# A change to a kernel

A Trainium2 kernel in raw Bass. Each change is traced through the code before it is run; then its result is given, and at the end why.

## The inputs

From the reference program:

~~~python
D_MODEL = 2048
BATCH = 1
SEQ = 256
DEPTH = 1
MIX_WIDTH = D_MODEL
CONV_WIDTH = MIX_WIDTH // 2
CONV_GROUPS = 8
CONV_K = 3
ATTN_WIDTH = MIX_WIDTH - CONV_WIDTH
N_DIFF_HEADS = 8
DIFF_DK = ATTN_WIDTH // N_DIFF_HEADS // 2
DIFF_DV = 2 * DIFF_DK
FFN_DIM = 5632
Q_BLOCK = 128
EPS = 1e-6
IN_COLS = 3 * CONV_WIDTH + 3 * ATTN_WIDTH
kernel_name = "hybrid_conv_diffattn_macaron_block"
_drawn_inputs = setup_inputs
def setup_inputs(seed: int = 0) -> dict:
    key = jax.random.key(seed)
    ks = jax.random.split(key, 20)
    f32 = jnp.float32
    def w(k, shape, fan_in):
        return jax.random.normal(k, shape, f32) * fan_in ** -0.5
    def gain(k, shape):
        return 1.0 + 0.05 * jax.random.normal(k, shape, f32)
    return {
        "x": jax.random.normal(ks[0], (BATCH, SEQ, D_MODEL), f32),
        "ffn1_norm": gain(ks[1], (DEPTH, D_MODEL)),
        "ffn1_w_gate": w(ks[2], (DEPTH, D_MODEL, FFN_DIM), D_MODEL),
        "ffn1_w_up": w(ks[3], (DEPTH, D_MODEL, FFN_DIM), D_MODEL),
        "ffn1_w_down": w(ks[4], (DEPTH, FFN_DIM, D_MODEL), FFN_DIM),
        "mix_norm": gain(ks[5], (DEPTH, D_MODEL)),
        "w_in": w(ks[6], (DEPTH, D_MODEL, IN_COLS), D_MODEL),
        "conv_w": w(ks[7], (DEPTH, CONV_K, CONV_WIDTH), CONV_K),
        "lambda_q1": 0.1 * jax.random.normal(ks[8], (DEPTH, DIFF_DK), f32),
        "lambda_k1": 0.1 * jax.random.normal(ks[9], (DEPTH, DIFF_DK), f32),
        "lambda_q2": 0.1 * jax.random.normal(ks[10], (DEPTH, DIFF_DK), f32),
        "lambda_k2": 0.1 * jax.random.normal(ks[11], (DEPTH, DIFF_DK), f32),
        "subln_w": gain(ks[12], (DEPTH, DIFF_DV)),
        "w_out": w(ks[13], (DEPTH, MIX_WIDTH, D_MODEL), MIX_WIDTH),
        "ffn2_norm": gain(ks[14], (DEPTH, D_MODEL)),
        "ffn2_w_gate": w(ks[15], (DEPTH, D_MODEL, FFN_DIM), D_MODEL),
        "ffn2_w_up": w(ks[16], (DEPTH, D_MODEL, FFN_DIM), D_MODEL),
        "ffn2_w_down": w(ks[17], (DEPTH, FFN_DIM, D_MODEL), FFN_DIM),
        "final_norm": gain(ks[18], (D_MODEL,)),
    }
def setup_inputs(seed=0):
    import zlib
    import numpy as np
    out = dict(_drawn_inputs(seed))
    spreads = {}
    factors = {'lambda_k1': 8.0, 'lambda_q2': 8.0, 'subln_w': 2.925, 'ffn2_norm': 3.661}
    for name, (base, spread) in spreads.items():
        noise = np.random.default_rng([zlib.crc32(name.encode()), seed]).standard_normal(out[name].shape)
        drawn = base * np.exp(spread * noise) if base else spread * noise
        out[name] = __import__('jax').numpy.asarray(drawn.astype(out[name].dtype))
    for name, factor in factors.items():
        out[name] = (out[name] * factor).astype(out[name].dtype)
    return out
~~~

## The kernel

This version passes the check below. Parts that the changes do not touch are left out, as marked.

~~~python
import concourse.bass as bass
from concourse import mybir
from contextlib import ExitStack
F32 = mybir.dt.float32
F32R = mybir.dt.float32r
I32 = mybir.dt.int32
ALU = mybir.AluOpType
ACT = mybir.ActivationFunctionType
P = 128
QUADS = 4
MOVED = 16 * QUADS * QUADS
D = 2048
SEQ = 256
TT = SEQ // P
FFN = 5632
HEADS = 8
DV = 128
DK = 64
KD = D // P
KF = FFN // P
W = 512
KC = 2
RING = 4
CD = KD // KC
CF = KF // KC
GROUPS = FFN // W
XG = D // W
BT = W // P
HALF = 1024
J = HALF // W
HJ = W // DV
# ... lines 32 to 41 left out
PAIRED = {Q: K, V: B}
# ... lines 43 to 47 left out
G, U, P1, P2, P3, P4, P5, P6, P7 = "G", "U", "P1", "P2", "P3", "P4", "P5", "P6", "P7"
# ... lines 49 to 71 left out
def forms_of(ffn, c):
    n, m = problems(ffn, c), problems(ffn, c + 1)
    out = []
    rest = [(c, p, q) for p in (P2, P4) for q in range(n)]
    chain = [(c + 1, p, q) for p in CHAIN for q in range(m)]
    after = LAST_AFTER if c == FIRST else CHAIN_AFTER.get((n, m), ())
    late = [(c, p, 0) for p in LATE] if (ffn, c) in LATE_AFTER else []
    more = [(c, p, 0) for p in MORE] if (ffn, c) in MORE_AFTER else []
    for kind, extra, after in ((G, rest + late, REST_AFTER.get(n, ()) + LATE_AFTER.get((ffn, c), ())),
                               (U, chain + more, after + MORE_AFTER.get((ffn, c), ()))):
# ... lines 82 to 92 left out
def mix_unit(u):
    if u in PAIRED:
        return (0, P1, 1, P5, 2, P3, 3, P6, 4, P7, P2, P4, 5)
# ... lines 96 to 100 left out
def skipped_chunks(u):
    return CD - len([k for k in mix_unit(u) if k not in CHAIN + (P2, P4)])
# ... lines 103 to 110 left out
def out_unit(g):
    if g == OUT_PAIR:
        return (0, P1, 1, P5, 2, P3, 3, P6, 4, P7, P2, 5, P4)
    return tuple(range(CD - out_skipped(g)))
def out_skipped(g):
    return 2 if g in (OUT_PAIR, OUT_PAIR + 1) else 0
def out_last(g):
    return out_unit(g)[-1]
# ... lines 119 to 126 stand in the diff
CH_FFN2 = CH_OUT + len(OUT_FORMS)
CH_END = CH_FFN2 + FORMS[1]
BLOCK_FORMS = {ch + f for ffn, ch in enumerate((CH_FFN1, CH_FFN2)) for f in range(FORMS[ffn]) if FFN_ORDER[ffn][f][1] not in (G, U)}
BLOCK_FORMS |= {CH_MIX + f for f, (_, _, k) in enumerate(MIX_ORDER) if k in CHAIN + (P2, P4)}
BLOCK_FORMS |= {CH_OUT + f for f, (_, k) in enumerate(OUT_FORMS) if k in CHAIN + (P2, P4)}
FORM_OF_RAW = [f for f in range(CH_END) if f not in BLOCK_FORMS]
RAW_OF = {f: m for m, f in enumerate(FORM_OF_RAW)}
# ... lines 134 to 156 left out
PR_DOWN1 = PR_FFN1 + GROUPS
PR_MIX = PR_DOWN1 + XG // 2
PR_OUT = PR_MIX + 3 * J
PR_FFN2 = PR_OUT + XG // 2
PR_DOWN2 = PR_FFN2 + GROUPS
TURNED_XM = 2 * XG
TURNED_X2 = TURNED_XM + 2 + HEADS
TB_X1 = 0
TB_XM = TB_X1 + 2 * XG
TB_HEAD = TB_XM + 2 * XG
TB_X2 = TB_HEAD + HEADS
# ... lines 168 to 176 left out
def hybrid_block(nc, x_in, wg1, wu1, wd1, w_in, w_out, wg2, wu2, wd2, gf, columns, lambdas, out):
    ctx = ExitStack()
    with ctx:
# ... lines 180 to 252 left out
        turn_in = sb("turn_in", [P, TT, W])
# ... lines 254 to 315 left out
        bank = [ctx.enter_context(nc.psum_tensor(f"bank{i}", [P, W], F32)) for i in range(8)]
        T_LOW, T_HIGH = (4, 5), (6, 7)
# ... lines 318 to 342 left out
        x_stored = sem("x_stored")
# ... lines 344 to 348 left out
        drained = [sem("drained_first"), sem("drained_second")]
        turned = sem("turned")
        turned_hi = sem("turned_hi")
        turned_lo = sem("turned_lo")
        squares_ready = sem("squares_ready")
# ... lines 354 to 356 left out
        block_turned = sem("block_turned")
        block_moved = sem("block_moved")
# ... lines 359 to 363 left out
        x_saved = sem("x_saved")
# ... lines 365 to 395 left out
        def _(sp):
            def load(f, w, pair, col):
# ... lines 398 to 400 left out
                src = w[0].rearrange("(k p) n -> p k n", p=P)[:, KC * pair:KC * pair + KC, bass.ds(col, W)]
                sp.dma_start(raw[m % RING][:], src).then_inc(raw_loaded[m % RING], 16)
            def load_x(g, rows=x_in[0]):
                src = rows.rearrange("(t p) n -> p t n", p=P)[:, :, g * W:(g + 1) * W]
                sp.dma_start(x[:, :, g * W:(g + 1) * W], src).then_inc(x_loaded[g], 16)
            def load_block(to, loaded, src_of, pair):
                w, col = src_of
                src = w[0].rearrange("(k p) n -> p k n", p=P)[:, KC * pair:KC * pair + KC, col:col + W]
                sp.dma_start(to[:], src).then_inc(loaded, 16)
# ... lines 410 to 418 left out
            def feed_mix(j, u):
                for k in mix_unit(u):
# ... lines 421 to 428 left out
                    if u == K and k == 4:
                        sp.wait_ge(lo_ready, CH_MIX + MIX_AT[j, Q, P4] + 1)
# ... lines 431 to 433 left out
                    if u == X and j + 1 < J:
                        if k == 1:
                            sp.wait_ge(lo_ready, CH_MIX + MIX_AT[j, V, P4] + 1)
# ... lines 437 to 441 left out
            def feed(ch, ffn, wg, wu, wd):
# ... lines 443 to 446 left out
                def block_free(c, p, q):
                    if c == FIRST:
                        sp.wait_ge(lo_ready, ch + AT[ffn, c - 2, P4, 1] + 1)
                        sp.wait_ge(chunk_used, ch + AT[ffn, c - 2, P7, 1] + 1)
                    elif c == LAST:
                        sp.wait_ge(chunk_used, ch + AT[ffn, FIRST, G, 0])
                        if q == 0:
                            sp.wait_ge(lo_ready, ch + AT[ffn, FIRST, {P7: L7, P4: L4}[p], 0] + 1)
# ... lines 455 to 475 left out
                def load_late_b12(c):
                    if c == FIRST:
                        sp.wait_ge(chunk_used, ch + AT[ffn, FIRST, G, 0])
                    else:
                        sp.wait_ge(lo_ready, ch + AT[ffn, LAST, P4, 0] + 1)
                    load_block(first_late_b12, late_b12_loaded, ups(c), problem_chunks(c, problems(ffn, c))[0])
                def load_late_b22(c):
                    if c == FIRST:
                        sp.wait_ge(chunk_used, ch + AT[ffn, GROUPS - 1, P4, 0] + 1)
# ... lines 485 to 517 left out
                for c in range(ROUNDS):
# ... lines 519 to 547 left out
                    elif n == 1 and m == 2:
                        load_b12(c + 1, 0)
                        sp.wait_ge(squares_ready, XG)
                        sp.wait_ge(turned, 2 * XG)
# ... lines 552 to 577 left out
                        up(c, 3)
                        up(c, 4)
                        up(c, 5)
                    elif m:
                        up(c, 1)
# ... lines 583 to 588 stand in the diff
                        load_b12(c + 1, 1)
                        up(c, 2)
                        load_b22(c + 1, 0)
                        load_b22(c + 1, 1)
                        up(c, 3)
# ... lines 594 to 599 left out
                    else:
                        for k in range(1, plain_chunks(ffn, c)):
# ... lines 602 to 611 left out
                            if ch == CH_FFN1 and c == LAST and k == 11:
                                sp.wait_ge(kept_added, 2)
                                sp.wait_ge(chunk_used, ch + AT[ffn, LAST, P4, 1] + 1)
# ... lines 615 to 619 left out
                    if c + 1 < ROUNDS:
                        last = plain_chunks(ffn, c + 1) - 1
                        for k in range(last):
# ... lines 623 to 638 left out
                            if c + 1 == FIRST and k == 7:
                                sp.wait_ge(lo_ready, ch + AT[ffn, FIRST, P4, 0] + 1)
# ... lines 641 to 651 left out
            def first_chunk(w):
                src = w[0].rearrange("(k p) n -> p k n", p=P)
# ... lines 654 to 656 left out
                sp.dma_start(raw[0][:, 0], src[:, 0, 0:W]).then_inc(half_loaded, 16)
                sp.dma_start(x[:, :, h:W], rows[:, :, h:W]).then_inc(x_loaded[0], 16)
                sp.dma_start(raw[0][:, 1], src[:, 1, 0:W]).then_inc(raw_loaded[0], 16)
# ... lines 660 to 689 left out
            for t in range(TT):
                for g in (1, 0, 3):
                    sp.wait_ge(scaled[g % 2], (t * XG + g) // 2 + 1)
                    cs = slice(g * W, (g + 1) * W)
                    sp.dma_start(out[0, t * P:(t + 1) * P, cs], x[:, t, cs]).then_inc(stored, 16)
            sp.wait_ge(stored, 16 * XG * TT)
        @block.tensor
        def _(pe):
# ... lines 698 to 739 left out
            def drained_before(second, pair):
                if pair > 0:
                    pe.wait_ge(drained[second], pair * TT)
            def mark_written(f, ffn, first):
                if ffn:
                    pe.wait_ge(squares_ready, 3 * XG)
# ... lines 746 to 849 left out
            def mix_product(j, u, p):
# ... lines 851 to 853 left out
                if p == P1:
                    pe.wait_ge(drained[1], (PR_MIX + 3 * j + u // 2) * TT)
# ... lines 856 to 859 left out
                if p == P3:
# ... lines 861 to 869 left out
                if p == P4:
                    product(f, 1, a_hi[1][1], a_lo[1][1])
            def first_unit():
                for kk in range(KC):
# ... lines 874 to 878 left out
                    if kk == 0:
                        pe.wait_ge(turned_lo, TB_X1 + 1)
# ... lines 881 to 886 left out
            def banks_free(pair, second):
                if not (isinstance(pair, int) and pair == 0):
                    pe.wait_ge(drained[second], pair * TT)
            def turn(src, banks, t, done):
                for b in range(2):
                    for kk in range(2):
                        blk = 2 * b + kk
                        mm = pe.transpose(bank[banks[b]][:, kk * SEQ + t * P:kk * SEQ + (t + 1) * P],
# ... lines 895 to 905 stand in the diff
                    pe.wait_ge(x_half if b == 0 else x_loaded[0], 16)
                for kk in range(2):
                    for t in range(TT):
                        mm = pe.transpose(bank[banks[b]][:, kk * SEQ + t * P:kk * SEQ + (t + 1) * P],
                                          x[:, t, g * W + (2 * b + kk) * P:g * W + (2 * b + kk + 1) * P], ident[:])
                mm.then_inc(turned, 1)
            def turn_x(g):
                if g >= 2:
                    pe.wait_ge(turned_lo, TB_X1 + 2 * (g - 1))
# ... lines 915 to 917 left out
            def feed_round(ch, pr, ffn, tbx, c, start=False, early=None):
                for g, kind, k in forms_of(ffn, c):
# ... lines 920 to 928 left out
                    second = kind == U
                    last = plain_chunks(ffn, c) - 1
                    if k == 0 and problems(ffn, c) and not second:
                        pe.wait_ge(snapped, snaps_before(ffn, c) + 4)
                    if k == 0 and not problems(ffn, c):
                        drained_before(second, pr + c - (c > 0))
# ... lines 935 to 942 left out
                    if c == 0 and kind == G:
                        pe.wait_ge(turned_lo, tbx + k + 1)
                    if ffn and c == LAST and second and k > last - RING + 1:
                        continue
                    if ffn and c == LAST and second and k == last - RING + 1:
                        for t in range(TT):
                            for kk in range(k, last + 1):
                                pe.wait_ge(lo_ready, ch + AT[ffn, c, kind, kk] + 1)
                                chunk(ch + AT[ffn, c, kind, kk], ffn, c, second, kk, opens=False, ends=(kk == last), tiles=(t,))
# ... lines 952 to 997 left out
            def scores(hb, h, j):
                if h == 0:
                    pe.wait_ge(part_moved, MOVED * (3 * j + 2))
# ... lines 1001 to 1004 left out
                for c in range(2):
                    cs = slice(c * DK, (c + 1) * DK)
# ... lines 1007 to 1016 left out
            def head_out(hb, h, pair):
                pe.wait_ge(attn_copied, hb + h + 1)
                if h == 0:
                    pe.wait_ge(drained[0], (pair + 2) * TT)
# ... lines 1021 to 1025 left out
            def turn_head(hb, tb, h):
                pe.wait_ge(heads_scaled, hb + h + 1)
                pe.wait_ge(turned_lo, tb + h)
                for t in range(TT):
                    mm = pe.transpose(bank[4][:, t * P:(t + 1) * P], head[:, t], ident[:])
                mm.then_inc(turned, 1)
# ... lines 1032 to 1039 left out
            def turn_gated(j):
                for t in range(TT):
                    pe.wait_ge(drained[1], (PR_MIX + 3 * j + 2) * TT + t + 1)
                    turn(part_s[C], (5, 6), t, conv_turned)
            for j, u, k in MIX_ORDER:
                pair, hb, tb = PR_MIX + 3 * j, HJ * j, TB_HEAD + HJ * j
                if k in CHAIN + (P2, P4):
# ... lines 1047 to 1050 left out
                elif k == 0:
                    banks_free(pair + u // 2, u % 2)
                if u == Q and k == 0:
                    pe.wait_ge(turned_lo, TB_XM + 2 * (XG - 1))
                if u == Q and skipped_chunks(u) + k >= CD - 2:
# ... lines 1056 to 1062 stand in the diff
                    s = CD * (u - B) + step
                    for h in range(HJ):
                        if s == 5 * h + 5:
                            head_out(hb, h, pair)
                        if s == 5 * h + 8:
                            turn_head(hb, tb, h)
# ... lines 1069 to 1072 left out
            def ready(k):
                if k in (0, 2, 3):
                    pe.wait_ge(turned_lo, TB_X2 - (HJ, 0, HJ // 2, 0)[k])
                if k == 4:
                    pe.wait_ge(conv_lo, 1)
                if k == 6:
# ... lines 1079 to 1085 stand in the diff
                m = RAW_OF[f]
                act.wait_ge(raw_loaded[m % RING], ring_count(m))
                if f >= RING:
                    act.wait_ge(chunk_used, f - RING + 1)
                act.activation(w_hi[f % RING][:], raw[m % RING][:], ACT.Copy).then_inc(hi_ready, 1)
            def high_product(f, ffn, c, p, q):
# ... lines 1092 to 1094 left out
                elif p == P3:
# ... lines 1096 to 1098 left out
                else:
                    act.wait_ge(summed[q], SUMS * n + {P5: 1, P6: 2, P7: 3, P4: 4}[p])
# ... lines 1101 to 1117 left out
            def high_mix(f):
                j, u, p = MIX_ORDER[f] if f < MIX_FORMS else (J, Q, f - MIX_FORMS)
                if p not in CHAIN + (P2, P4):
# ... lines 1121 to 1125 left out
                elif p == P3:
# ... lines 1127 to 1129 left out
                else:
                    act.wait_ge(summed[0], SUMS * n + {P5: 1, P6: 2, P7: 3, P4: 4}[p])
                act.wait_ge(chunk_used, CH_MIX + f - RING + 1)
                act.activation(w_hi[(CH_MIX + f) % RING][:], mix_form_in(p), ACT.Copy).then_inc(hi_ready, 1)
            def keep_part(j, u, p):
                second = PAIRED[u]
# ... lines 1136 to 1145 left out
            def split_x(tb, banks, gain, hi, k0, halves=range(2), whole=None):
                for b in halves:
                    act.wait_ge(turned, tb + b + 1)
# ... lines 1149 to 1159 left out
            def split_hidden(hid, c):
                act.wait_ge(hid_moved[hid // GROUPS], MOVED * (c + 1))
# ... lines 1162 to 1172 left out
            def scale_last(t):
                act.wait_ge(x_saved, 3 * XG + 1 + t)
                act.wait_ge(rstd_ready, 4 + t)
                for g in range(0, XG, 2):
                    cs = slice(g * W, (g + 1) * W)
                    act.activation(x[:, t, cs], x[:, t, cs], ACT.Copy, scale=rstd[:, t:t + 1]).then_inc(scaled[0], 1)
                act.wait_ge(scaled[0], (t + 1) * XG // 2)
                act.dma_start(out[0, t * P:(t + 1) * P, cs], x[:, t, cs]).then_inc(stored, 16)
            def squares(src, q, waits, junk, last=False):
                if not (isinstance(q, int) and q == 0):
                    act.wait_ge(sums_taken, q)
                for t in range(TT):
                    waits(t)
                    a = act.activation(junk[t], src[:, t], ACT.Square, accum_out=sq[:, t:t + 1])
                    if last:
                        a.then_inc(last_squares, 1)
                        act.wait_ge(last_squares, t + 1)
                        act.wait_ge(sums_scaled, 1)
                        act.activation(orstd[:, t:t + 1], sq[:, t:t + 1], ACT.Sqrt, bias=ssum[:, t:t + 1], scale=1.0 / D)\
                           .then_inc(last_roots, 1)
                        scale_last(t)
                if not last:
                    a.then_inc(squares_ready, 1)
            def unit_done(ch_end, pair, second, t):
                if t == 0:
                    act.wait_ge(upper_done, pair * 2 + second + 1)
                else:
                    act.wait_ge(chunk_used, ch_end)
            def feed_round(ch, pr, ffn, norm, c, start=False, early=None):
                n, m, nx = problems(ffn, c), problems(ffn, c + 1), c + 1
                q0, r = (XG, 3 * XG)[ffn], (0, 2 * XG)[ffn]
                def squared(g):
                    squares(turn_in, q0 + g, lambda t: act.wait_ge(drained[g % 2], (pr + GROUPS + g // 2) * TT + t + 1),
                            (bank[4][:], bank[5][:]), last=(ffn == 1 and g == XG - 1))
                def gated(t):
                    unit_done(ch + AT[ffn, c, G, plain_chunks(ffn, c) - 1] + 1, pr + c, 0, t)
                    act.activation(gate[:, t], bank[4 * (c % 2) + t][:], ACT.Silu, scale=rstd[:, t:t + 1]).then_inc(drained[0], 1)
                def free_before(second):
                    if pr + c > 0:
                        act.wait_ge(drained[second], (pr + c) * TT)
# ... lines 1213 to 1228 left out
                for i, (g, kind, k) in enumerate(ahead_of(ffn, c)):
# ... lines 1230 to 1246 left out
                    if c == 0:
                        if at == (1, P1, 0):
                            split_tokens(1, 0, token_use(ffn, 1, 0) + 1)
                        if at == (0, U, 2):
                            act.wait_ge(rstd_ready, norm)
                            if pr > 0:
                                act.wait_ge(drained[1], pr * TT)
# ... lines 1254 to 1368 left out
            def split_last(tb, r):
                act.wait_ge(gcol_ready, r + XG)
                split_x(tb, T_HIGH, gcol, xT_hi, BT * (XG - 1))
            def split_block(r, g):
                act.wait_ge(gcol_ready, r + g + 1)
                act.wait_ge(block_moved, MOVED * (r * (XG - 1) // XG + g + 1))
# ... lines 1375 to 1379 left out
            def high_out(f):
                p = OUT_FORMS[f][1] if f < len(OUT_FORMS) else None
                if p not in CHAIN + (P2, P4):
# ... lines 1383 to 1386 left out
                elif p == P3:
# ... lines 1388 to 1390 left out
                else:
                    act.wait_ge(summed[0], SUMS * OUT_GROUPS_BEFORE + {P5: 1, P6: 2, P7: 3, P4: 4}[p])
                act.wait_ge(chunk_used, CH_OUT + f - RING + 1)
                act.activation(w_hi[(CH_OUT + f) % RING][:], out_form_in(p), ACT.Copy).then_inc(hi_ready, 1)
            def project(pr, q, r, early):
                for f, (g, k) in enumerate(OUT_FORMS):
                    high_out(f + RING)
                    if g == 0:
                        early(k)
                    if (g, k) in OUT_BLOCK_AT:
                        split_block(r, OUT_BLOCK_AT[g, k])
# ... lines 1402 to 1408 stand in the diff
                    act.wait_ge(conv_turned, 2 * j + b + 1)
                    act.activation(upad[:, 2 * b:2 * b + 2, 2:SEQ + 2], bank[5 + b][:].rearrange("p (a n) -> p a n", a=2),
                                   ACT.Copy).then_inc(conv_copied, 1)
            def split_conv(j):
                act.wait_ge(conv_ready, j + 1)
# ... lines 1414 to 1432 left out
            for f, (j, u, k) in enumerate(MIX_ORDER):
                pair, hb, tb = PR_MIX + 3 * j, HJ * j, TB_HEAD + HJ * j
# ... lines 1435 to 1438 left out
                if u == C and k == CD - 1:
                    for t in range(TT):
                        unit_done(CH_MIX + MIX_AT[j, u, k] + 1, pair + u // 2, u % 2, t)
                        act.activation(part_s[u][:, t], bank[2 * (u % 2) + t][:], ACT.Copy,
                                       scale=rstd[:, t:t + 1]).then_inc(drained[u % 2], 1)
                for step in mix_steps(u, k) if k not in CHAIN + (P2, P4) else ():
                    s = CD * (u - B) + step
                    for h in range(HJ):
# ... lines 1447 to 1453 left out
                        if s == 5 * h + 8:
                            act.wait_ge(turned, TURNED_XM + 2 + hb + h + 1)
# ... lines 1456 to 1470 left out
                if u == V and k == 2:
                    act.wait_ge(part_moved, MOVED * (3 * j + 1))
# ... lines 1473 to 1486 left out
        def _(dve):
            steps = Steps(dve, vector_step)
            link = steps.link
            def low(f, src=None):
                dve.wait_ge(hi_ready, f + 1)
                if src is None:
                    src = raw[RAW_OF[f] % RING]
# ... lines 1494 to 1516 left out
            def mix_tokens(ch):
                dve.wait_ge(turned_lo, TB_XM + 2)
# ... lines 1519 to 1521 left out
            def out_tokens():
                tiles = slice(OUT_TILES, OUT_TILES + 2 * KC)
                dve.wait_ge(chunk_used, CH_MIX + MIX_AT[J - 1, V, P7] + 1)
                dve.wait_ge(turned_lo, TB_HEAD + HJ)
# ... lines 1526 to 1534 left out
            def token_blocks(c, q, ch, ffn):
                s = sums_of_tokens(c, q)[0]
                k = KC * problem_chunks(c, q)[0]
                if c < GROUPS:
                    dve.wait_ge(turned_lo, (TB_X1, TB_X2)[ffn] + 2 * XG)
                    if ffn == 0:
                        dve.sem_inc(token_sums[q], 1)
# ... lines 1542 to 1569 left out
            def split_x(tb, banks, gain, hi, lo, k0, halves=range(2), ready=False):
                for b in halves:
                    if not ready:
                        dve.wait_ge(turned_hi, tb + b + 1)
# ... lines 1574 to 1580 left out
                    v.then_inc(turned_lo, 1)
# ... lines 1582 to 1584 left out
            def turn_quads(src, done):
                for t in range(TT):
                    v = turn_half(src, t)
                v.then_inc(done, 1)
# ... lines 1589 to 1602 left out
            def add_squares(q):
                if not (isinstance(q, int) and q == 0):
                    dve.wait_ge(sums_taken, q)
                dve.wait_ge(squares_ready, q + 1)
                dve.tensor_tensor(ssum[:], ssum[:], sq[:], ALU.add).then_inc(sums_taken, 1)
            def norm_factor(groups_before):
                dve.wait_ge(sums_taken, groups_before)
                inverse_root(nv[:], ssum[:], rstd[:], D)
                dve.sem_inc(rstd_ready, 1)
                link(dve.memset(ssum[:], 0.0))
            def finish(t):
# ... lines 1614 to 1619 left out
                dve.sem_inc(rstd_ready, 1)
                dve.wait_ge(x_saved, 3 * XG + 1 + t)
                for g in range(1, XG, 2):
                    cs = slice(g * W, (g + 1) * W)
                    dve.tensor_scalar(x[:, t, cs], x[:, t, cs], rstd[:, ts], None, ALU.mult).then_inc(scaled[1], 1)
            def unit_done(ch_end, pair, second, t):
                if t == 0:
                    dve.wait_ge(upper_done, pair * 2 + second + 1)
                else:
                    dve.wait_ge(chunk_used, ch_end)
            def times_gate(ffn, pr, c):
                if problems(ffn, c - 1):
                    dve.wait_ge(drained[0], (pr + c) * TT)
                    dve.wait_ge(drained[1], (pr + c) * TT)
                    link(dve.tensor_tensor(turn_in[:], turn_in[:], gate[:], ALU.mult))
            def feed_round(ch, pr, ffn, c, start=False, early=None):
                n, m, nx, hid = problems(ffn, c), problems(ffn, c + 1), c + 1, GROUPS * ffn
                (b11, b12, b22), q0, r = blocks(nx), (XG, 3 * XG)[ffn], (0, 2 * XG)[ffn]
                def add_kept(g):
# ... lines 1639 to 1641 left out
                    cs = slice(g * W, (g + 1) * W)
                    dve.tensor_tensor(x[:, :, cs], x[:, :, cs], kept_down[:], ALU.add).then_inc(kept_added, 1)
                def settle(g):
                    b, second, end = GROUPS + g // 2, g % 2, ffn and g == XG - 1
                    dve.wait_ge(squares_ready, q0 + g)
                    dve.wait_ge(x_saved, r + g + 1)
                    dve.wait_ge(x_loaded[g], 48 if ffn else 32)
                    dve.wait_ge(late_added, LATE_SUMS * (late_before(ffn, b) + late_problems(ffn, b)))
                    if g % 2:
                        dve.wait_ge(kept_added, 2 * ffn + g // 2 + 1)
                    if g > 0 and not ffn:
                        dve.wait_ge(turned_lo, TB_XM + 2 * g)
                    if g == 0:
                        dve.wait_ge(hid_lo, hid + GROUPS)
                    if end:
                        dve.wait_ge(sums_taken, 4 * XG - 1)
                        dve.tensor_scalar(ssum[:], ssum[:], 1.0 / D, EPS, ALU.mult, ALU.add).then_inc(sums_scaled, 1)
                        dve.wait_ge(sums_scaled, 1)
                    for t in range(TT):
                        unit_done(ch + AT[ffn, b, U if second else G, plain_chunks(ffn, b) - 1] + 1, pr + b, second, t)
                        dve.scalar_tensor_tensor(out=turn_in[:, t], in0=bank[4 * (b % 2) + 2 * second + t][:], scalar=0.5,
                                                 in1=x[:, t, g * W:(g + 1) * W], op0=ALU.mult, op1=ALU.add)\
                           .then_inc(drained[second], 1)
                        if end:
                            finish(t)
                def turn_block(g):
                    dve.wait_ge(drained[g % 2], (pr + GROUPS + g // 2 + 1) * TT)
                    turn_quads(turn_in, block_turned)
# ... lines 1670 to 1687 left out
                def late_add(i, more=0):
# ... lines 1689 to 1691 left out
                    cs = slice(g * W, (g + 1) * W)
# ... lines 1693 to 2028 left out
            def split_last(tb):
                split_x(tb + 2 * (XG - 1), T_HIGH, gcol, xT_hi, xT_lo, BT * (XG - 1))
            def split_block(tb, g):
                for b in range(BT):
                    if b % 2 == 0:
                        dve.wait_ge(turned_hi, tb + 2 * g + b // 2 + 1)
                    for t in range(TT):
                        ts = slice(t * P, (t + 1) * P)
                        v = dve.scalar_tensor_tensor(
                            out=xT_lo[:, BT * g + b, ts].rearrange("p (q i) -> p q i", q=QUADS), in0=turned_in[:, :, b, t],
                            scalar=gcol[:, b:b + 1], op0=ALU.mult, op1=ALU.subtract,
                            in1=xT_hi[:, BT * g + b, ts].bitcast(F32).rearrange("p (q i) -> p q i", q=QUADS))
                    if b % 2:
                        v.then_inc(turned_lo, 1)
            def low_out(f):
# ... lines 2044 to 2046 left out
                low(CH_OUT + f, out_form_in(p) if p in CHAIN + (P2, P4) else None)
# ... lines 2048 to 2051 left out
                if p == P3:
# ... lines 2053 to 2064 left out
            def out_add(i):
                p, of, far, t = ((P1, 5, 0, 0), (P5, 4, 1, 1), (P6, 5, 1, 0), (P3, 4, 1, 0), (P7, 5, 0, 1), (P7, 5, 1, 1))[i]
                cs = slice((OUT_PAIR + far) * W, (OUT_PAIR + far + 1) * W)
                dve.wait_ge(x_saved, 1 + XG)
                dve.wait_ge(chunk_used, CH_OUT + OUT_AT[OUT_PAIR, p] + 1)
                if i in (3, 5):
                    dve.wait_ge(out_added, {3: 3, 5: 2}[i])
# ... lines 2072 to 2096 stand in the diff
                        if k == 4:
                            out_add(3)
                        if k == P7:
                            out_add(4)
                        if k == P2:
                            out_add(5)
                    low_out(f + RING)
                    if g == 0:
# ... lines 2105 to 2114 stand in the diff
                    dve.wait_ge(conv_copied, 2 * j + 2)
                for b in range(BT):
                    if tap == 0:
                        v = dve.tensor_scalar(conv[:, b], upad[:, b, 0:SEQ], cw[:, 0, b:b + 1], None, ALU.mult)
                    else:
                        v = dve.scalar_tensor_tensor(out=conv[:, b], in0=upad[:, b, tap:tap + SEQ], scalar=cw[:, tap, b:b + 1],
                                                     in1=conv[:, b], op0=ALU.mult, op1=ALU.add)
                link(v)
            def times_b(j):
                dve.wait_ge(part_moved, MOVED * (3 * j + 3))
                link(dve.tensor_tensor(by_quads(conv[:]), by_quads(conv[:]), by_rows(bT[:]), ALU.mult))
                dve.sem_inc(conv_ready, 1)
            def split_conv(j):
                dve.wait_ge(conv_hi, j + 1)
                dve.sem_inc(conv_free, 1)
# ... lines 2130 to 2139 left out
            def lambda_dots():
                dve.wait_ge(lam_loaded, 16)
                for n in range(2):
                    link(dve.tensor_tensor_reduce(lam_rows[:, 2 * n], lam_rows[:, 2 * n], lam_rows[:, 2 * n + 1], 1.0, 0.0,
                                                  ALU.mult, ALU.add, lam_dot[:, n:n + 1]))
                dve.sem_inc(lam_dots, 1)
                link(dve.tensor_scalar(sub_col[:], cols[:, COL_SUB:COL_SUB + 1], 1.0 - LAMBDA_INIT, None, ALU.mult))
# ... lines 2147 to 2149 left out
            dve.wait_ge(turned, 1)
            for k in range(2):
                v = dve.tensor_scalar(xT_hi[:, k], bank[T_LOW[0]][:, k * SEQ:(k + 1) * SEQ], cols[:, k:k + 1], None, ALU.mult)
            v.then_inc(half_turned, 1)
            dve.wait_ge(half_turned, 1)
            dve.sem_inc(turned_hi, 1)
# ... lines 2156 to 2169 left out
            for f, (j, u, k) in enumerate(MIX_ORDER):
                pair, hb, tb = PR_MIX + 3 * j, HJ * j, TB_HEAD + HJ * j
                if f + 1 == MIX_FORMS or MIX_ORDER[f + 1][1] != u:
                    if u == X:
                        dve.wait_ge(drained[0], (pair + 3) * TT)
                        for t in range(TT):
                            unit_done(CH_MIX + f + 1, pair + 2, 1, t)
                            dve.scalar_tensor_tensor(out=part_s[C][:, t], in0=bank[2 + t][:], scalar=rstd[:, t:t + 1],
                                                     in1=part_s[C][:, t], op0=ALU.mult, op1=ALU.mult)\
                               .then_inc(drained[1], 1)
                    elif u != C:
                        dve.wait_ge(snapped, mix_snaps_before(j, u) + 4)
                        for t in range(TT):
                            unit_done(CH_MIX + f + 1, pair + u // 2, u % 2, t)
                            dve.scalar_tensor_tensor(out=part_s[u][:, t], in0=bank[2 * (u % 2) + t][:], scalar=rstd[:, t:t + 1],
                                                     in1=part_s[u][:, t], op0=ALU.mult, op1=ALU.add)\
                               .then_inc(drained[u % 2], 1)
                for step in mix_steps(u, k) if k not in CHAIN + (P2, P4) else ():
                    s = CD * (u - B) + step
                    for h in range(HJ):
# ... lines 2190 to 2197 left out
                        if s == 5 * h + 8:
                            dve.wait_ge(turned_hi, tb + h + 1)
                            tile = bass.ds(j * HJ + (KD // 2 + h), 1)
                            dve.scalar_tensor_tensor(out=yT_lo[:, tile, :].rearrange("p a n -> p (a n)"),
                                                     in0=bank[4][:, 0:SEQ], scalar=sub_col[:, 0:1],
                                                     in1=yT_hi[:, tile, :].rearrange("p a n -> p (a n)").bitcast(F32),
                                                     op0=ALU.mult, op1=ALU.subtract).then_inc(turned_lo, 1)
                        if s == 5 * h + 1:
                            dve.wait_ge(scores_ready, n)
                            dve.memset(spare[:], 0.0)
                            for c in range(2):
                                for t in range(TT):
                                    cs = slice(t * P, t * P + (t + 1) * P)
# ... lines 2211 to 2213 left out
                            dve.tensor_scalar(negmax[:], rowmax[:], -SCALE, None, ALU.mult).then_inc(masked, 1)
                        if s == 5 * h + 2:
# ... lines 2216 to 2218 left out
                            for t in range(TT):
                                cs = slice(t * P, t * P + (t + 1) * P)
                                link(dve.tensor_scalar(attn[:, cs], probs[:, 0, cs], rinv[:, t:t + 1], None, ALU.mult))
                            for t in range(TT):
                                cs = slice(t * P, t * P + (t + 1) * P)
# ... lines 2224 to 2229 left out
                if u in (K, V, C) and k == 0:
                    n = (K, V, C).index(u)
                    dve.wait_ge(drained[(u - 1) % 2], (pair + (u - 1) // 2 + 1) * TT)
                    if 3 * j + n > 0:
                        dve.wait_ge(part_moved, MOVED * (3 * j + n))
                    turn_quads(part_s[u - 1], part_turned)
# ... lines 2236 to 2248 left out
            project(PR_OUT, 2 * XG, XG, last_conv)
            for c in range(ROUNDS):
                feed_round(CH_FFN2, PR_FFN2, 1, c, early=(lambda: split_last(TB_X2)) if c == 0 else None)
        @block.gpsimd
        def _(pool):
# ... lines 2254 to 2268 left out
            def keep_x(g):
                pool.wait_ge(x_saved, 1 + XG + g + 1)
                dst = x_kept.rearrange("(t p) n -> p t n", p=P)[:, :, g * W:(g + 1) * W]
                pool.dma_start(dst, x[:, :, g * W:(g + 1) * W]).then_inc(x_stored, 16)
            def save(pr, tb, gain, r):
                for g in range(XG):
                    n = (XG - 1) * r + g + 1
# ... lines 2276 to 2286 stand in the diff
            def move_hidden(f):
                for c in range(1, GROUPS + 1):
                    pool.wait_ge(hid_turned, f * GROUPS + c)
                    move(turned_in, hid_moved[f])
# ... lines 2291 to 2295 left out
            pool.sem_inc(x_saved, 1)
            move_hidden(0)
            save(PR_DOWN1, TB_XM, COL_GM, 0)
# ... lines 2299 to 2303 left out
            save(PR_OUT, TB_X2, COL_G2, 1)
            def gain(g, t):
                cs = slice(g * W, (g + 1) * W)
                pool.wait_ge(drained[g % 2], (PR_DOWN2 + g // 2) * TT + t + 1)
                gains = (gfin_left, gfin_right)[g // 2][:, (g % 2) * W:(g % 2 + 1) * W]
                return pool.tensor_tensor(x[:, t, cs], turn_in[:, t], gains, ALU.mult)
            move_hidden(1)
            pool.wait_ge(chunk_used, CH_FFN2 + AT[1, FIRST, G, 0])
            for to, cs in ((gfin_left, slice(0, D // 2)), (gfin_right, slice(D // 2, D))):
                pool.dma_start(to[:], gf.rearrange("(a n) -> a n", a=1)[:, cs].broadcast_to([P, D // 2])).then_inc(gfin_loaded, 16)
            pool.wait_ge(gfin_loaded, 32)
            for g in range(XG - 1):
                for t in range(TT):
                    p = gain(g, t)
                p.then_inc(x_saved, 1)
            for t in range(TT):
                gain(XG - 1, t).then_inc(x_saved, 1)
# ... lines 2321 to 2346 left out
~~~

## The check

Each version is built for the chip and then run in the instruction-level simulator with its race detector on. The run must end, and the outputs must be finite and agree with the reference within bounds. A version can fail by a data race, a semaphore race, a deadlock, NaN or inf, wrong values, a read of memory that it has not written, or a refusal by the build. The simulator fills memory that was never written with NaN and refuses most reads of bytes that still belong to an earlier tile. The race detector takes semaphore waits and drains, with what follows from them, as order. Queue order serves between TensorE's matmuls and transposes, except in the row-tile case below; on another engine it does not order a compute instruction's write after an earlier compute instruction's read, whatever the distance. It also counts as data races, when nothing orders them, two engines on one PSUM bank and 32-partition quadrant, reads included; two matmuls from different row tiles of one tiling mode into one bank and quadrant; and two Pool instructions in which different Q7 cores both read or both write the same 16 partitions, the cores being counted from each operand's start partition. A wait on an engine's compute instruction covers its earlier compute instructions. Most reads of SBUF or PSUM bytes last written under another tensor's name are refused, padding included.

## Change 1, to the kernel above

~~~diff
--- before.py
+++ after.py
@@ -119,8 +119,9 @@
 OUT_PAIR = 1
 OUT_FORMS = [(g, k) for g in range(XG) for k in out_unit(g)]
 OUT_AT = {form: f for f, form in enumerate(OUT_FORMS)}
-OUT_BLOCK_AT = {(1, P3): 0, (3, 0): 1, (3, 6): 2}
-OUT_SETTLED_AT = {(0, 7): 0, (1, P4): 1, (3, 0): 2, (3, 7): 3}
+OUT_BLOCK_AT = {(2, 0): 0, (3, 0): 1, (3, 6): 2}
+OUT_SETTLED_AT = {(0, 7): 0, (1, P4): 1, (2, 5): 2, (3, 7): 3}
+OUT_TURNED_AT = {(0, 7): 0, (1, P4): 1, (3, 0): 2}
 CH_FFN1 = 0
 CH_MIX = CH_FFN1 + FORMS[0]
 CH_OUT = CH_MIX + MIX_FORMS
@@ -583,6 +584,8 @@
                         load_b12(c + 1, 0)
                         if ffn:
                             sp.wait_ge(x_stored, 16 * XG)
+                            sp.wait_ge(squares_ready, 3 * XG)
+                            sp.wait_ge(turned, TURNED_X2 + 2)
                         else:
                             sp.wait_ge(squares_ready, XG)
                             sp.wait_ge(turned, 2 * XG)
@@ -895,11 +898,11 @@
                                           src[:, t, blk * P:(blk + 1) * P], ident[:])
                     if t == TT - 1:
                         mm.then_inc(done, 1)
-            def turn_drained(tb, pair, second):
+            def turn_drained(tb, pair, second, src):
                 pe.wait_ge(turned_lo, tb)
                 for t in range(TT):
                     pe.wait_ge(drained[second], pair * TT + t + 1)
-                    turn(turn_in, T_HIGH, t, turned)
+                    turn(src, T_HIGH, t, turned)
             def turn_half(b, g=0):
                 banks = T_LOW if g % 2 == 0 else T_HIGH
                 if g == 0:
@@ -1056,7 +1059,7 @@
                     pe.wait_ge(turned_lo, TB_XM + skipped_chunks(u) + k + 1)
                 mix_chunk(CH_MIX + MIX_AT[j, u, k], u, k)
                 if u == Q and k == 1 and j == 0:
-                    turn_drained(TB_XM + 2 * (XG - 1), PR_DOWN1 + XG // 2 - 1, 1)
+                    turn_drained(TB_XM + 2 * (XG - 1), PR_DOWN1 + XG // 2 - 1, 1, turn_in)
                 if u == Q and k == 0 and j > 0:
                     turn_gated(j - 1)
                 for step in mix_steps(u, k):
@@ -1079,7 +1082,7 @@
                     pe.wait_ge(conv_lo, 2)
             project(CH_OUT, PR_OUT, yT_hi, yT_lo, ready=ready, order=OUT_ORDER, early=lambda: turn_gated(J - 1))
             feed_forward(CH_FFN2, PR_FFN2, 1, TB_X2, False,
-                         early=lambda: turn_drained(TB_X2 + 2 * (XG - 1), PR_OUT + XG // 2 - 1, 1))
+                         early=lambda: turn_drained(TB_X2 + 2 * (XG - 1), PR_OUT + XG // 2 - 1, 1, x[:, :, (XG - 1) * W:]))
         @block.scalar
         def _(act):
             def high(f):
@@ -1402,7 +1405,7 @@
                     if (g, k) in OUT_SETTLED_AT:
                         b = OUT_SETTLED_AT[g, k]
                         dump = 6 if b < 2 else 4
-                        squares(turn_in, q + b, lambda t: act.wait_ge(drained[b % 2], (pr + b // 2) * TT + t + 1),
+                        squares(x[:, :, b * W:(b + 1) * W], q + b, lambda t: act.wait_ge(drained[b % 2], (pr + b // 2) * TT + t + 1),
                                 (bank[dump][:], bank[dump + 1][:]))
             def split_gated(j):
                 for b in range(2):
@@ -2072,25 +2075,21 @@
                 dve.tensor_tensor(x[:, t, cs], bank[of][:], x[:, t, cs], ALU.add).then_inc(out_added, 1)
             def project(pr, q, r, early):
                 def settle(b):
-                    dve.wait_ge(squares_ready, q + b)
-                    dve.wait_ge(x_saved, r + b + 1)
-                    if b > 0:
-                        dve.wait_ge(turned_lo, TB_X2 + 2 * b)
+                    cs = slice(b * W, (b + 1) * W)
+                    dve.wait_ge(x_saved, r + 1)
                     if b in (OUT_PAIR, OUT_PAIR + 1):
                         dve.wait_ge(out_added, LATE_SUMS)
                     for t in range(TT):
                         unit_done(CH_OUT + OUT_AT[b, out_last(b)] + 1, pr + b // 2, b % 2, t)
-                        dve.scalar_tensor_tensor(out=turn_in[:, t], in0=bank[2 * (b % 2) + t][:], scalar=1.0,
-                                                 in1=x[:, t, b * W:(b + 1) * W], op0=ALU.mult, op1=ALU.add)\
-                           .then_inc(drained[b % 2], 1)
-                    if b < XG - 1:
-                        dve.wait_ge(drained[b % 2], (pr + b // 2 + 1) * TT)
-                        turn_quads(turn_in, block_turned)
+                        dve.scalar_tensor_tensor(out=x[:, t, cs], in0=bank[2 * (b % 2) + t][:], scalar=1.0,
+                                                 in1=x[:, t, cs], op0=ALU.mult, op1=ALU.add).then_inc(drained[b % 2], 1)
+                def turn_block(b):
+                    dve.wait_ge(drained[b % 2], (pr + b // 2 + 1) * TT)
+                    dve.wait_ge(block_moved, MOVED * (XG - 1 + b))
+                    turn_quads(x[:, :, b * W:(b + 1) * W], block_turned)
                 for f, (g, k) in enumerate(OUT_FORMS):
-                    if (g, k) in OUT_SETTLED_AT and g != 3:
+                    if (g, k) in OUT_SETTLED_AT:
                         settle(g)
-                    if (g, k) == (3, 7):
-                        settle(3)
                     if g == OUT_PAIR:
                         if k == P1:
                             out_add(0)
@@ -2105,10 +2104,10 @@
                         early(k)
                     if (g, k) in OUT_BLOCK_AT:
                         split_block(TB_X2, OUT_BLOCK_AT[g, k])
-                    if (g, k) == (3, 0):
-                        settle(2)
-                    if (g, k) in OUT_SETTLED_AT and OUT_SETTLED_AT[g, k] < XG - 1:
-                        add_squares(q + OUT_SETTLED_AT[g, k])
+                    if (g, k) in OUT_TURNED_AT:
+                        turn_block(OUT_TURNED_AT[g, k])
+                    if (g, k) in OUT_SETTLED_AT and g < XG - 1:
+                        add_squares(q + g)
             def convolve(j, tap):
                 if tap == 0:
                     dve.wait_ge(cw_ready, j + 1)
@@ -2276,11 +2275,15 @@
                     pool.wait_ge(turned_lo, tb + 2 * g)
                     pool.tensor_copy(gcol[:], cols[:, gain + BT * g:gain + BT * g + BT]).then_inc(gcol_ready, 1)
                     pool.wait_ge(drained[g % 2], (pr + g // 2 + 1) * TT)
-                    pool.tensor_copy(x[:, :, g * W:(g + 1) * W], turn_in[:]).then_inc(x_saved, 1)
+                    if r == 0:
+                        pool.tensor_copy(x[:, :, g * W:(g + 1) * W], turn_in[:]).then_inc(x_saved, 1)
+                    else:
+                        pool.sem_inc(x_saved, 1)
                     if g < XG - 1:
                         pool.wait_ge(block_turned, n)
-                        pool.wait_ge(squares_ready, XG * (r + 1) + g + 1)
-                        pool.wait_ge(x_saved, 1 + XG * r + g + 1)
+                        if r == 0:
+                            pool.wait_ge(squares_ready, XG * (r + 1) + g + 1)
+                            pool.wait_ge(x_saved, 1 + XG * r + g + 1)
                         move(turned_in, block_moved)
                     if r == 1:
                         keep_x(g)
~~~

### Trace

1. Hunks in order.
 - Tables: OUT_BLOCK_AT moves block 0 from (1, P3) to (2, 0). OUT_SETTLED_AT moves block 2 from (3, 0) to (2, 5). OUT_TURNED_AT is new.
 - SP: two more waits in FFN2 (`squares_ready` 12, `turned` TURNED_X2 + 2).
 - PE: `turn_drained` takes `src`. The mix passes turn_in and FFN2 passes x columns 1536 to 2047.
 - ACT: project squares read x.
 - DVE: settle writes x in place and drops the `squares_ready` and per-block `turned_lo` waits. turn_block is separate and waits `block_moved`. split and add_squares calls are re-keyed.
 - Pool: for r == 1, `sem_inc(x_saved)` replaces the copy, and two waits before `move` go.

2. Are the table keys real last forms? CD = 8. Unit 0 is range(8), so it ends at 7. Unit 1 ends at P4. Unit 2 is range(8 - 2), so it ends at 5. Unit 3 ends at 7. Every settle therefore runs at its own unit's last form, with `g` equal to the block, and `OUT_AT[b, out_last(b)]` is that form.

3. Does settle at (2, 5) starve PE? Iteration f calls low_out(f + 4), so form f was made four iterations earlier. From PE, settle(2) needs only `upper_done` and `chunk_used` through its own form, the pattern of settle(0). ACT meets the same `chunk_used` value in high_out(f + RING). No cycle appears.

4. First access to x: is the r = 0 copy complete? r = XG = 4, so settle waits `x_saved` 5. That is the initial increment plus four Pool copies. For blocks 1 and 2, `dve.wait_ge(out_added, LATE_SUMS)` also orders the earlier in-place adds. out_add(5) comes at P2 and settle(1) at P4, which is later. The operand of the STT is the same x element as its output, in SBUF fp32, with one PSUM input, which is legal.

5. Can the Pool `sem_inc` on x_saved overtake the r = 0, g = 3 copy and fake a 5? An increment of the sequencer alone is no completion signal. However, Pool first waits `drained[0]` >= (PR_OUT + 1) * 2, and both drains of block 0 follow DVE's wait for 5. The copy is therefore complete. Values then go 6, 7, 8, 9, and `keep_x(g)` waits 6 + g, its own increment. FFN2 settle starts at 9, which is consistent.

6. keep_x reads x block g by DMA. Pool has waited `drained[g % 2]` for both t of that block: for g = 3, (PR_OUT + 2) * 2 on drained[1]. Settle's writes are covered, and concurrent ACT and PE accesses are reads.

7. The turning pipeline.
 - DVE turn_block(0) at (0, 7) waits MOVED * 3, all r = 0 blocks. Pool then needs `block_turned` 4 and moves block 0.
 - turn_block(1) at (1, P4) waits MOVED * 4. Pool g = 0 needs only `turned_lo` TB_X2, the drains and block_turned 4, so it arrives.
 - ACT split_block(0) at (2, 0) waits r*(XG-1)//XG + 1 = 4 moves. DVE splits after it, giving `turned_lo` TB_X2 + 2, which lets Pool g = 1 go; block_turned 5 is already present.
 - At (3, 0) both engines split block 1 after five moves, then DVE turns block 2, waiting MOVED * 5, and splits it at (3, 6) after six moves. No cycle.
 - Can other increments meet a wait? Block 1's moves need turned_lo TB_X2 + 2, which follows ACT's wait for four, and block_turned 5, which follows DVE's wait. Block 2's moves need turned_lo TB_X2 + 4, after both waits for five: ACT's is before turned_hi, but DVE's turn_block(2) wait comes after split_block(1).

8. That last point is examined further: block 2's moves also need `block_turned` 6, and its increment comes from turn_block(2) after its wait for five. Closed by `pool.wait_ge(block_turned, n)`.

9. Why had Pool waited squares and x_saved before `move`? The definition of turned_in is left out; a layout over turn_in's bytes would explain it. In that case moved data overwrites turn_in. In the project nothing now reads turn_in as a settled block: squares, turns, keep_x and the last PE transpose all take x. The mix-phase readers of turn_in are behind the `turned_lo` TB_X2 wait. Overwriting turned_in for g = 1 and 2 still waits `turned_lo` tb + 2 * g, after ACT's and DVE's splits. The next FFN2 writes follow PE's wait for `turned_lo` TB_X2 + 6, its `turned`, `turned_hi` and DVE's split_last.

10. Squares dump banks. b = 2 now runs on ACT at (2, 5) into banks 4 and 5. Could DVE's out_add still read them? ACT waits drained[0] for block 2, which follows `out_added` LATE_SUMS, itself after the product waits. b = 3 reuses 4 and 5 after `sums_taken` q + 3, which follows add_squares for b = 2. b = 0 and 1 use 6 and 7. PE's later transposes into 6 and 7 follow turned_lo TB_X2 + 6, which DVE reached after add_squares(q + 1). FFN2 `mark_written` keeps its squares_ready 12 wait.

11. add_squares(q + g) at (2, 5): DVE settles first, ACT squares, DVE waits squares_ready q + 3. ACT's own wait is sums_taken q + 2, already given at (1, P4). No deadlock.

12. When does x get other contents? FFN2 SP waits x_stored 64, which after Pool's order also implies block_turned 4 to 6, so the DVE reads of blocks 0 to 2 are finished. The added `squares_ready` 12 covers ACT's reads (q = 8, four blocks). TURNED_X2 = 8 + 2 + 8 = 18, and `turn` increments twice, so 20 covers PE's read of block 3. Can SP starve PE here? The kinds run G, then U, and G chunks 6 and 7 need the last block's `turned_lo`. The turning thus precedes U 1, and SP has issued all G and U through 1. The exact early call is left out, but `pe.wait_ge(turned_lo, tbx + k + 1)` bounds it. Load_b12(c + 1, 0) before the wait is left out in its target; FFN1 likewise places its guard for x readers after it.

13. Slices: `src[:, t]` and `src[:, t, blk * P:...]` on x[:, :, cs] give [128, 512] and [128, 128] fp32. turn_half's body is left out; its argument has the shape of turn_in with a longer row step. Values kept in x equal the former copy of turn_in, so the residual is unchanged.

14. Forecast: no fault is found. The riskiest new access is the late read of x by ACT squares and the PE transpose while SP may reload those bytes; the two added SP waits close it. The residual risk is an unseen writer to x in FFN2 or the body of turn_half.

Verdict before the run: it passes the check (chance of passing: 83 in 100).

### Result

The version passed the check. It also gave the right result on a Trainium2 chip.

## Why change 1 passed

A near version failed with a data race:

~~~text
RaceCondition: Single-core race (core 0)
WRITE(second_b12) without proper synchronization with prior op READ(x) which is PE instruction #4736, but this WRITE is only synchronized with PE instructions through #4731. The current op is SDMA packets on HWDGE queue of SP (qSPDynamicHW) engines 0,1,2,3,4,5,6,7,8,9,10,11,12,13,14,15 (#416 on engine 0).
Prior Instruction I-6827 :  PE Matmult wait:S[drained_second]>=42 out=[dt.float32@bank6_set+128:[[512, 128], [1, 128]]] in=[dt.float32@ident_set:[[128, 128], [1, 128]], dt.float32@x_set+3584:[[4096, 128], [1, 128]]] start_tensor_calc=True stop_tensor_calc=True is_transpose=True tile_size=(128, 128) tile_position=(0, 0) 
[cut]
~~~

From that version to this one:

~~~diff
--- before.py
+++ after.py
@@ -585,4 +585,6 @@
                         if ffn:
                             sp.wait_ge(x_stored, 16 * XG)
+                            sp.wait_ge(squares_ready, 3 * XG)
+                            sp.wait_ge(turned, TURNED_X2 + 2)
                         else:
                             sp.wait_ge(squares_ready, XG)
~~~

The weakest place is the reuse of x in FFN2. This change makes the last block's readers take x itself: `turn(src, T_HIGH, t, turned)` with `x[:, :, (XG - 1) * W:]` on PE, and ACT's `squares(x[:, :, b * W:(b + 1) * W], ...`. SP later loads weight blocks there. The message shows second_b12 overlapping x, though its definition is left out.

`sp.wait_ge(x_stored, 16 * XG)` covers the stores and the drains before them, but not these two readers. `sp.wait_ge(turned, TURNED_X2 + 2)`, that is 20, waits for both of PE's increments for block 3. `sp.wait_ge(squares_ready, 3 * XG)`, that is 12, waits for ACT's fourth project block.

The near version lacks exactly these two lines. Its message names a PE transpose reading x_set+3584, which is 2048 + 1536: t = 1, first 128 columns of block 3. Its wait `drained_second>=42` is (PR_OUT + 2) * 2 with PR_OUT = 19. SP's write, likely `load_b12(c + 1, 1)`, was ordered only through PE #4731, while the read is #4736. The deciding rule, from the message and the check, is that a DMA write must be ordered, by waits or drains and what follows from them, after every earlier read of its bytes by a compute engine. What omitting only the squares wait would do is not run.

The trace in hindsight. The forecast was right. Step 12 decided it: it found both SP waits and matched them to the right readers, with 12 and 20 recounted correctly. Step 9 rested on a guess about the layout of turned_in and the left-out mix readers. Step 12 left the target of the first `load_b12(c + 1, 0)` and the exact place of the early call open, and step 13 left the DVE body of turn_half open. The pass settles these for the race check and the values, without showing the unseen lines. The near run confirms step 14's choice of riskiest access for the PE transpose; the ACT half has no run of its own.

To carry over. When a change makes consumers read a long-lived buffer instead of a staging copy, list every new reader on each engine and check that the waits before the later load over those bytes cover each reader's completion, not only the store of that buffer.
